# A change to a kernel

A Trainium2 kernel in raw Bass. Each change is traced through the code before it is run; then its result is given, and at the end why.

## The inputs

From the reference program:

~~~python
D_MODEL = 1024
BATCH = 1
SEQ = 256
DEPTH = 2
GRID_W = 64
HEAD_DIM = 64
Q_BLOCK = 128
NORM_EPS = 1e-6
NEG_INF = -1e30
ROPE_THETA = 500000.0
PARTIAL_ROPE_DIM = HEAD_DIM // 4
GQA_Q_HEADS = 8
GQA_KV_HEADS = 2
GQA_GROUP = GQA_Q_HEADS // GQA_KV_HEADS
AXIAL_THETA = 10000.0
MLA_HEADS = 8
MLA_Q_RANK = 256
MLA_KV_RANK = 128
MLA_NOPE_DIM = 64
MLA_ROPE_DIM = 32
MLA_V_DIM = 64
MLA_ROPE_THETA = 10000.0
AB_SPLITS = (GQA_Q_HEADS * HEAD_DIM,
             GQA_Q_HEADS * HEAD_DIM + GQA_KV_HEADS * HEAD_DIM,
             GQA_Q_HEADS * HEAD_DIM + 2 * GQA_KV_HEADS * HEAD_DIM,
             GQA_Q_HEADS * HEAD_DIM + 2 * GQA_KV_HEADS * HEAD_DIM + MLA_Q_RANK,
             GQA_Q_HEADS * HEAD_DIM + 2 * GQA_KV_HEADS * HEAD_DIM + MLA_Q_RANK + MLA_KV_RANK)
AB_IN_WIDTH = AB_SPLITS[-1] + MLA_ROPE_DIM
AB_OUT_WIDTH = GQA_Q_HEADS * HEAD_DIM + MLA_HEADS * MLA_V_DIM
DIL_CONFIGS = ((128, 1), (512, 4), (2048, 16))
DIL_GROUPS = len(DIL_CONFIGS)
D_FF = 3584
def setup_inputs(seed: int = 0) -> dict:
    key = jax.random.key(seed)
    ks = list(jax.random.split(key, 32))
    counter = [0]
    def nk():
        counter[0] += 1
        return ks[counter[0] - 1]
    def w(shape, fan_in):
        return jax.random.normal(nk(), shape, jnp.float32) * (fan_in ** -0.5)
    def g(shape):
        return 1.0 + 0.05 * jax.random.normal(nk(), shape, jnp.float32)
    D = D_MODEL
    return {
        'x': jax.random.normal(nk(), (BATCH, SEQ, D), jnp.float32),
        'p': jax.random.normal(nk(), (DEPTH, BATCH, SEQ, PLE_DIM), jnp.float32),
        'mix_pre_g': g((DEPTH, D)),
        'mix_post_g': g((DEPTH, D)),
        'ffn_pre_g': g((DEPTH, D)),
        'ffn_post_g': g((DEPTH, D)),
        'ple_w_proj': w((DEPTH, PLE_DIM, D), PLE_DIM),
        'ple_gate_norm_g': g((DEPTH, D)),
        'ple_w_gate': w((DEPTH, D, D), D),
        'ple_post_g': g((DEPTH, D)),
        'ab_w_in': w((N_EVEN, D, AB_IN_WIDTH), D),
        'gqa_q_norm_g': g((N_EVEN, HEAD_DIM)),
        'gqa_k_norm_g': g((N_EVEN, HEAD_DIM)),
        'mla_q_norm_g': g((N_EVEN, MLA_Q_RANK)),
        'mla_w_uq': w((N_EVEN, MLA_Q_RANK, MLA_HEADS * (MLA_NOPE_DIM + MLA_ROPE_DIM)), MLA_Q_RANK),
        'mla_kv_norm_g': g((N_EVEN, MLA_KV_RANK)),
        'mla_w_ukv': w((N_EVEN, MLA_KV_RANK, MLA_HEADS * (MLA_NOPE_DIM + MLA_V_DIM)), MLA_KV_RANK),
        'ab_w_out': w((N_EVEN, AB_OUT_WIDTH, D), AB_OUT_WIDTH),
        'ffn_w_gate': w((N_EVEN, D, D_FF), D),
        'ffn_w_up': w((N_EVEN, D, D_FF), D),
        'ffn_w_down': w((N_EVEN, D_FF, D), D_FF),
        'dil_w_qkv': w((N_ODD, D, DIL_IN_WIDTH), D),
        'dil_w_out': w((N_ODD, DIL_OUT_WIDTH, D), DIL_OUT_WIDTH),
        'moe_w_router': w((N_ODD, D, N_EXPERTS), D),
        'moe_w_gate': w((N_ODD, N_EXPERTS, D, D_FF_EXPERT), D),
        'moe_w_up': w((N_ODD, N_EXPERTS, D, D_FF_EXPERT), D),
        'moe_w_down': w((N_ODD, N_EXPERTS, D_FF_EXPERT, D), D_FF_EXPERT),
    }
def setup_inputs(seed=0):
    import zlib
    import numpy as np
    out = dict(_drawn_inputs(seed))
    spreads = {}
    factors = {}
    for name, (base, spread) in spreads.items():
        noise = np.random.default_rng([zlib.crc32(name.encode()), seed]).standard_normal(out[name].shape)
        drawn = base * np.exp(spread * noise) if base else spread * noise
        out[name] = __import__('jax').numpy.asarray(drawn.astype(out[name].dtype))
    for name, factor in factors.items():
        out[name] = (out[name] * factor).astype(out[name].dtype)
    return out
~~~

## The kernel

This version passes the check below. Parts that the changes do not touch are left out, as marked.

~~~python
from contextlib import ExitStack
import numpy as np
import concourse.bass as bass
from concourse import mybir
P = 128
F32 = mybir.dt.float32
F32R = mybir.dt.float32r
I32 = mybir.dt.int32
ACT = mybir.ActivationFunctionType
ALU = mybir.AluOpType
AX_X = mybir.AxisListType.X
SEQ, D = 256, 1024
T = SEQ // P
# ... lines 14 to 16 left out
HD = 64
NQ, NKV = 8, 2
ZQ, ZK, ZV, ZCQ, ZCKV, ZKR, ZW = 0, 512, 640, 768, 1024, 1152, 1184
MH, MN, MR = 8, 64, 32
MQ = MN + MR
# ... lines 22 to 24 left out
FC = 512
NFC = FF // FC
FT = FC // P
DH, DG = 8, 3
PD, PK = 256, 2
NE = 8
BANK = 512
# ... lines 32 to 35 left out
C_ABOUT, N_ABOUT = C_UKV + 1, 4
C_FFN, N_FFN = C_ABOUT + N_ABOUT, 6 * NFC
C_PLE0, N_PLE = C_FFN + N_FFN, 5
C_QKV, N_QKV = C_PLE0 + N_PLE, 18
C_DOUT, N_DOUT = C_QKV + N_QKV, 2
C_MOE = C_DOUT + N_DOUT
# ... lines 42 to 62 left out
def hybrid_encoder(nc, x, p, mix_pre_g, mix_post_g, ffn_pre_g, ffn_post_g, ple_w_proj, ple_gate_norm_g,
# ... lines 64 to 67 left out
    with ctx:
        def sb(name, shape, dt=F32):
            return ctx.enter_context(nc.sbuf_tensor(name, shape, dt))
        def sem(name):
            return ctx.enter_context(nc.semaphore(name))
        ps = ctx.enter_context(nc.psum_tensor("ps", [P, 8, BANK], F32))
        raw = sb("raw", [P, RAW, SLOT])
        whi = sb("whi", [P, SPLIT, SLOT], F32R)
        wlo = sb("wlo", [P, SPLIT, SLOT], F32R)
        h = sb("h", [P, T, D])
        xn = sb("xn", [P, T, D])
        xTh = sb("xTh", [P, KD, SEQ], F32R)
        xTl = sb("xTl", [P, KD, SEQ], F32R)
        gb = sb("gb", [P, 3, D])
        tab = sb("tab", [P, TAB_RES])
        gT = sb("gT", [P, 51])
# ... lines 84 to 90 stand in the diff
        hrs = sb("hrs", [P, T, 12])
        smax = sb("smax", [P, 3, T])
        snm = sb("snm", [P, 3, T])
        ssum = sb("ssum", [P, 3, T])
        srec = sb("srec", [P, 3, T])
        rt = sb("rt", [P, 10, T * NE])
        rs = sb("rs", [P, 8, T])
        posm = sb("posm", [P, T, JOBS])
        gate = sb("gate", [P, T, JOBS])
        full = sb("full", [P, NE])
        fulli = sb("fulli", [P, NE], I32)
        ARENA, FR_ARENA = 10752, 4096
        arena = sb("arena", [P, ARENA])
        fr_arena = sb("fr_arena", [P, FR_ARENA], F32R)
        taken = [0, 0]
        def carve(n, reset=None, fr=0):
            if reset is not None:
                taken[fr] = reset
            a = taken[fr]
            taken[fr] += n
            assert taken[fr] <= (ARENA, FR_ARENA)[fr]
            return (arena, fr_arena)[fr][:, a:a + n]
# ... lines 113 to 115 left out
        ident = table("ident")
        xf = xn[:, :, :].rearrange("p t n -> p (t n)")
# ... lines 118 to 120 left out
        zl = carve(T * (ZW - ZCQ)).rearrange("p (t n) -> p t n", t=T)
        zv = carve(T * NKV * HD).rearrange("p (t n) -> p t n", t=T)
        rows = carve(MH * MQ * T)
# ... lines 124 to 155 left out
        acc = carve(T * D).rearrange("p (t n) -> p t n", t=T)
        sel = carve(T * P).rearrange("p (t n) -> p t n", t=T)
        selg = carve(T * P).rearrange("p (t n) -> p t n", t=T)
        selT = carve(T * P).rearrange("p (t n) -> p t n", t=T)
        moetab = carve(3 * P)
        tri, ones, iota = (moetab[:, i * P:(i + 1) * P] for i in range(3))
        xr = carve(KD * SEQ).rearrange("p (k n) -> p k n", k=KD)
        xgh = carve(KD * P, 0, 1).rearrange("p (k n) -> p k n", k=KD)
        xgl = carve(KD * P, None, 1).rearrange("p (k n) -> p k n", k=KD)
# ... lines 165 to 171 stand in the diff
        grow_in = sem("grow_in")
        wr_in = sem("wr_in")
# ... lines 174 to 177 left out
        p_in = sem("p_in")
        slot_in = [sem(f"slot_in{i}") for i in range(RAW)]
# ... lines 180 to 192 stand in the diff
        xn_ok = sem("xn_ok")
        xn_tr = sem("xn_tr")
        xp_ok = sem("xp_ok")
        xh_ok = sem("xh_ok")
        xT_ok = sem("xT_ok")
# ... lines 198 to 202 left out
        ph_ok = sem("ph_ok")
        m_xgp = sem("m_xgp")
# ... lines 205 to 211 stand in the diff
        z_ok = sem("z_ok")
        hss_ok = sem("hss_ok")
        hrs_ok = sem("hrs_ok")
# ... lines 215 to 233 left out
        f_silu = sem("f_silu")
        f_u = sem("f_u")
        f_h = sem("f_h")
# ... lines 237 to 243 stand in the diff
        d_tr = sem("d_tr")
        dT_ok = sem("dT_ok")
# ... lines 246 to 254 left out
        m_xg = sem("m_xg")
# ... lines 256 to 264 left out
        m_acc = sem("m_acc")
# ... lines 266 to 280 left out
        for kind, c, half in FFN:
# ... lines 282 to 291 left out
        def load(eng, n, source, tiles, width, rounds=0):
            if n >= RAW:
                eng.wait_ge(split_ok, n - RAW + 1 + N_FFN * rounds)
# ... lines 295 to 298 left out
        def chunk_hi(act, n, rounds=0):
            act.wait_ge(slot_in[n % RAW], 16 * (n // RAW + 1) + 16 * (N_FFN // RAW) * rounds)
            if n >= SPLIT:
                act.wait_ge(chunk_used, n - SPLIT + 1 + N_FFN * rounds)
            w = width_of(n)
            act.activation(whi[:, n % SPLIT, 0:w], raw[:, n % RAW, 0:w], ACT.Copy).then_inc(whi_ok, 1)
        def chunk_lo(dve, n, rounds=0):
            dve.wait_ge(whi_ok, n + 1 + N_FFN * rounds)
# ... lines 307 to 309 left out
        def chunk(pe, n, tiles, width, rounds=0):
            pe.wait_ge(split_ok, n + 1 + N_FFN * rounds)
# ... lines 312 to 319 left out
        def used(eng, n, rounds=0):
            eng.wait_ge(chunk_used, n + 1 + N_FFN * rounds)
        Y_BEFORE = [0, 1, 2, 4, 5, 7]
        Y_CHUNK = {0: C_FFN - 1, 1: C_PLE0 - 1, 3: C_MOE - 1}
        def product(i, q):
            t, half = divmod(q, 2)
            if i == 4:
                return xr[:, 4 * half:4 * half + 4, t * P:(t + 1) * P]
            return xprod[:, q, :].rearrange("p (k n) -> p k n", k=4)
        def output_ready(eng, j, t):
            if j in Y_CHUNK and t:
                used(eng, Y_CHUNK[j])
            else:
                eng.wait_ge(y_ok, Y_BEFORE[j] + t + 1)
        def first_or_used(eng, s, count, n, second, rounds=0):
# ... lines 335 to 338 left out
        def gates_ready(eng, l, t):
            if l == 0 and t:
                used(eng, C_QKV - 1)
            else:
                eng.wait_ge(pl_mm, 2 * l - (1 if l else 0) + t + 1)
        def hidden_used(eng, r, c):
            used(eng, C_MOE - 1 if c < 2 else C_MOE + FFN_AT["d", c - 2, 1], r)
        def of(x, n):
            return x.unsqueeze(2).to_broadcast([P, x.shape[1], n])
        def bank(b, n=BANK):
            return ps[:, b, 0:n]
# ... lines 350 to 355 stand in the diff
        def probs(u):
            return (probs0 if u < N_U0 else probs1)[:, u % 3, :]
# ... lines 358 to 381 left out
        def _(pool):
# ... lines 383 to 389 left out
            pool.dma_start(grow[:, 0, :], rows_of(gqa_q_norm_g, HD)).then_inc(grow_in, 16)
            pool.dma_start(grow[:, 1, :], rows_of(gqa_k_norm_g, HD)).then_inc(grow_in, 16)
            for n, g in enumerate((mix_post_g, ffn_post_g, ple_post_g)):
                pool.dma_start(gb[:, n, :], rows_of(g[0:1, :], D)).then_inc(gb_in[n], 16)
            pool.dma_start(wr[:, :, :], kt_rows(moe_w_router[0])).then_inc(wr_in, 16)
            pool.wait_ge(oT_ok, N_U0 // 2)
            pool.dma_start(pe_rows, p[0, 0].rearrange("(p t) n -> p t n", t=T)).then_inc(p_in, 16)
            pool.wait_ge(h_ok, 2 * 3)
            for n, g in enumerate((mix_post_g, ffn_post_g, ple_post_g)):
                pool.dma_start(gb[:, n, :], rows_of(g[1:2, :], D)).then_inc(gb_in[n], 16)
# ... lines 400 to 402 left out
            pool.dma_start(moetab, tables[:, TAB_MOE:TAB_MASK]).then_inc(moetab_in, 16)
            pool.dma_start(pe_rows, p[1, 0].rearrange("(p t) n -> p t n", t=T)).then_inc(p_in, 16)
# ... lines 405 to 420 stand in the diff
            def pre(i):
                for t in range(T):
                    if i == 0:
# ... lines 424 to 432 stand in the diff
                    at = (slice(None), slice(4 * half, 4 * half + 4), slice(t * P, (t + 1) * P))
                    upper(xTh[at], product(i, q), xh_ok)
# ... lines 435 to 443 stand in the diff
                    if u >= 3:
                        act.wait_ge(pr_tr, u - 2)
                    s = GQA_SCALE if u < N_GQA else MLA_SCALE
                    for t in range(T):
                        last = act.activation(probs(u)[:, t * SEQ:(t + 1) * SEQ],
                                              ps[:, S_BANK[u % 3], t * SEQ:(t + 1) * SEQ], ACT.Exp,
                                              bias=snm[:, u % 3, t:t + 1], scale=s, accum_out=ssum[:, u % 3, t:t + 1])
                else:
                    last = act.activation(probs(u), probs(u), ACT.Exp, bias=snm[:, u % 3, 0:1],
                                          accum_out=ssum[:, u % 3, 0:1])
                last.then_inc(sc_exp, 1)
            def prT(u):
                act.wait_ge(pr_tr, u + 1)
                act.wait_ge(pv_mm, u)
                copy(prT_buf, bank(T_BANK[u % 2])).then_inc(prT_ok, 1)
            def attention(first, n, per):
                for i in range(n + 3):
# ... lines 461 to 464 left out
                    if i >= 3 and (i - 3) % per == per - 1:
                        u = first + i - 3
# ... lines 467 to 475 stand in the diff
                        first_or_used(act, f_g, f0 * NFC + c + 1, n0 + s, b, r)
                        if c:
                            act.wait_ge(fp_ok, f0 * 2 * NFC + 2 * c - 1 + b)
                        act.activation(sg[:, 2 * b:2 * b + 2, :].rearrange("p f n -> p (f n)"), bank(b),
                                       ACT.Silu).then_inc(f_silu, 1)
                if kind == "u" and half:
                    if c >= 2:
                        used(act, n0 + FFN_AT["d", c - 2, 1], r)
                    for b in range(2):
                        act.wait_ge(fp_ok, f0 * 2 * NFC + 2 * c + b + 1)
# ... lines 486 to 491 stand in the diff
            for t in range(T):
                first_or_used(act, z_mm, 1, C_UQ - 1, t)
                zb = ps[:, 3 * t:3 * t + 3, :]
                copy(zqk[:, t, 0:384], zb[:, 0, 0:384])
                copy(zqk[:, t, 384:ZV], zb[:, 1, 0:ZV - 384])
                copy(zv[:, t, :], zb[:, 1, ZV - 384:384])
# ... lines 498 to 514 stand in the diff
                first_or_used(act, up_mm, 1, C_UQ, t)
                copy(qm[:, t, :, :].rearrange("p h n -> p (h n)").rearrange("p (b n) -> p b n", b=2),
                     ps[:, 2 * t:2 * t + 2, 0:384], hrs[:, t, 10:11]).then_inc(up_ok, 1)
            ahead(C_UKV + 2)
            act.wait_ge(qk_tr, 3)
            for t in range(T):
                first_or_used(act, up_mm, 2, C_UKV, t)
                kv = pair(4 + 2 * t).rearrange("p (h n) -> p h n", h=MH)
                copy(km[:, t, :, 0:MN], kv[:, :, 0:MN], hrs[:, t, 11:12])
                copy(vm[:, t, :, :], kv[:, :, MN:], hrs[:, t, 11:12]).then_inc(up_ok, 1)
            ahead(C_UKV + 3)
            for b in range(4):
                act.wait_ge(m_tr, b + 1)
                copy(qmT[0:MQ, 2 * b:2 * b + 2, :].rearrange("p h n -> p (h n)"), ps[0:MQ, b, :]).then_inc(mqT_ok, 1)
# ... lines 529 to 548 stand in the diff
                n = C_QKV + 2 * c + 1
                ahead(n + 2)
                for t in range(T):
                    first_or_used(act, dz_mm, c + 1, n, t)
                    src = bank(2 * (c % 2) + t)
                    if kind == 2:
                        copy(dv[:, g, t, :], src).then_inc(dz_ok, 1)
                    else:
# ... lines 557 to 559 left out
                        copy(xn[:, t, (qi % 2) * 512:(qi % 2) * 512 + 512], src).then_inc(dz_ok, 1)
# ... lines 561 to 565 left out
            act.activation(rs[:, 5, :], rs[:, 4, :], ACT.Exp).then_inc(r_eg, 1)
# ... lines 567 to 574 left out
            def expert(r):
                for j, (kind, c, half) in enumerate(FFN):
                    chunk_hi(act, C_MOE + j + 2, r)
                    if (kind, half) == ("g", 1):
                        used(act, C_MOE + j, r)
                        act.wait_ge(m_h, r * NFC + c + 1)
                        act.activation(msg, bank(0), ACT.Silu).then_inc(m_silu, 1)
# ... lines 582 to 585 left out
                for half in range(2):
# ... lines 587 to 591 left out
                    copy(ysb[:, half * BANK:(half + 1) * BANK], bank(4 + half)).then_inc(m_ysb, 1)
                for s in (f_silu, fh_ok):
                    act.sem_inc(s, 2 * NFC)
            def full_expert(r):
                act.wait_ge(m_xg, r * 2 + 3)
# ... lines 597 to 604 left out
            with act.Fori(0, NE) as e:
                many = act.value_load(fulli[0:1, bass.ds(e, 1)], min_val=0, max_val=1)
                with act.If(many > 0):
                    full_expert(e)
# ... lines 609 to 618 stand in the diff
            post(5, lambda t: xn[:, t, :])
        @block.vector
        def _(dve):
            steps = [0]
            def link(ins):
                steps[0] += 1
                ins.then_inc(dve_step, 1)
                dve.wait_ge(dve_step, steps[0])
            ahead = Ahead(chunk_lo, dve)
            def lower(out, whole, hi, ok):
# ... lines 629 to 636 stand in the diff
                    dve.wait_ge(xh_ok, 4 * i + q + 1)
                    at = (slice(None), slice(4 * half, 4 * half + 4), slice(t * P, (t + 1) * P))
                    lower(xTl[at], product(i, q), xTh[at], xT_ok)
                for q in range(4):
# ... lines 641 to 647 stand in the diff
                if i == 4:
                    return rest
                rest(3)
            def post(j, y):
# ... lines 652 to 662 stand in the diff
                dve.tensor_tensor(a, rows_, cos, ALU.mult)
                lo, hi = slice(0, half), slice(half, 2 * half)
                dve.tensor_tensor(b[..., lo], rows_[..., hi], sin[..., lo], ALU.mult)
                link(dve.tensor_tensor(b[..., hi], rows_[..., lo], sin[..., hi], ALU.mult))
                return dve.tensor_tensor(out, a, b, ALU.add)
            def maxes(u):
                dve.wait_ge(sc_mm, u + 1)
                b = u % 3
                if u < N_U0:
                    s = GQA_SCALE if u < N_GQA else MLA_SCALE
                    link(dve.tensor_reduce(smax[:, b, :], bank(S_BANK[b]).rearrange("p (t n) -> p t n", t=T), AX_X, ALU.max))
                    dve.tensor_scalar(snm[:, b, :], smax[:, b, :], -s, None, ALU.mult).then_inc(sc_max, 1)
                else:
                    if u >= N_U0 + 3:
                        dve.wait_ge(pr_tr, u - 2)
                    link(dve.tensor_tensor_reduce(out=probs(u), in0=bank(S_BANK[b]), in1=mask[:, u % T, :],
                                                  scale=HD ** -0.5, scalar=-3e38, op0=ALU.add, op1=ALU.max,
                                                  accum_out=smax[:, b, 0:1]))
                    dve.tensor_scalar(snm[:, b, 0:1], smax[:, b, 0:1], -1.0, None, ALU.mult).then_inc(sc_max, 1)
# ... lines 682 to 691 left out
            def attention(first, n, per):
                for i in range(n + 3):
# ... lines 694 to 697 left out
                    if i >= 3 and (i - 3) % per == per - 1:
                        u = first + i - 3
# ... lines 700 to 717 stand in the diff
                    for b in range(2):
                        dve.wait_ge(f_silu, f0 * 2 * NFC + 2 * c + b + 1)
                        first_or_used(dve, f_u, f0 * NFC + c + 1, n0 + s, b, r)
                        if c:
                            dve.wait_ge(f_h, f0 * 2 * NFC + 2 * c)
                        dve.tensor_tensor(hp[:, 2 * b:2 * b + 2, :].rearrange("p f n -> p (f n)"),
                                          sg[:, 2 * b:2 * b + 2, :].rearrange("p f n -> p (f n)"),
                                          bank(2 + b), ALU.mult).then_inc(fp_ok, 1)
# ... lines 726 to 731 left out
            dve.memset(eps[:, :], EPS).then_inc(eps_ok, 1)
# ... lines 733 to 747 left out
            link(q)
            pre(0)
            ahead(C_UQ + 1)
            for t in range(T):
                dve.wait_ge(lat_tr, t + 1)
                dve.tensor_tensor(lat[:, :, t * P:(t + 1) * P], bank(6 + t, 3 * P).rearrange("p (k n) -> p k n", k=3),
                                  of(gT[:, 48:51], P), ALU.mult).then_inc(lp_ok, 1)
            dve.wait_ge(z_ok, T)
            sq = xf[:, 0:T * ZV].rearrange("p (t n) -> p t n", t=T)
# ... lines 757 to 769 stand in the diff
                    n = heads * HD
                    src = zqk[:, t, first:first + n]
                    v5 = "p (h a f n) -> p h a f n"
                    cos = rot[:, 2 * i, t:t + 1, :].to_broadcast([P, heads, HD])
# ... lines 774 to 776 left out
                    dve.tensor_tensor(sa[:, 0:n].rearrange("p (h n) -> p h n", h=heads),
                                      src.rearrange("p (h n) -> p h n", h=heads), cos, ALU.mult)
# ... lines 779 to 783 left out
                    if t == 0 and i == 0:
                        dve.wait_ge(hrs_ok, 1)
# ... lines 786 to 795 left out
            for t in range(T):
                dve.wait_ge(qk_tr, t + 1)
                dve.tensor_copy(qT[:, :, t * P:(t + 1) * P], bank(t).rearrange("p (c n) -> p c n", c=4)).then_inc(qkT_ok, 1)
            dve.wait_ge(qk_tr, 3)
            dve.tensor_copy(kT.rearrange("p j n -> p (j n)"), bank(2)).then_inc(qkT_ok, 1)
# ... lines 801 to 809 left out
            link(rotate(kro, zl[:, :, ZKR - ZCQ:], mlC, mlS, MR // 2, ka, kb))
            dve.tensor_copy(km[:, :, :, MN:], kro.unsqueeze(2).to_broadcast(hb)).then_inc(mrow_ok, 1)
            ahead(C_UKV + 3)
            for b in range(4):
                dve.wait_ge(m_tr, 4 + b + 1)
                dve.tensor_copy(kmT[0:MQ, 2 * b:2 * b + 2, :].rearrange("p h n -> p (h n)"), ps[0:MQ, 4 + b, :]).then_inc(mkT_ok, 1)
# ... lines 816 to 832 stand in the diff
            da, db = (dtmp[:, i, 0:256].rearrange("p (t h n) -> p t h n", t=T, h=DH) for i in range(2))
            def dil_T(qi):
                g, kind = divmod(qi, 2)
                for t in range(T):
                    dve.wait_ge(d_tr, 2 * qi + t + 1)
                    dve.tensor_copy((dq, dk)[kind][:, g, :, t * P:(t + 1) * P],
                                    bank(4 + 2 * (qi % 2) + t).rearrange("p (c n) -> p c n", c=4)).then_inc(dT_ok, 1)
# ... lines 840 to 874 left out
            dve.tensor_tensor(rt[:, 6, :], rt[:, 2, :], rt[:, 5, :], ALU.add).then_inc(r_mask, 1)
# ... lines 876 to 899 left out
            def gathered(r):
                for half in range(2):
                    dve.wait_ge(m_ga, r * 2 + half + 2)
                    dve.wait_ge(m_xg, r * 2 + 1)
                    a = GAIN["ffn"] + KD + 4 * half
                    dve.tensor_tensor(xgp[:, 4 * half:4 * half + 4, :], bank(6 + half).rearrange("p (k n) -> p k n", k=4),
                                      of(gT[:, a:a + 4], P), ALU.mult).then_inc(m_xgp, 1)
# ... lines 907 to 913 left out
            def expert(r):
                for j, (kind, c, half) in enumerate(FFN):
# ... lines 916 to 918 left out
                    if (kind, half) == ("u", 1):
# ... lines 920 to 922 left out
                        dve.tensor_tensor(mh[:, c % 2, :], msg, bank(1), ALU.mult).then_inc(m_h, 1)
                        if c == 1:
                            dve.wait_ge(m_st, r + 2)
                            dve.wait_ge(m_sc, r * 4 + 1)
                            dve.tensor_copy(selT.rearrange("p t n -> p (t n)"), bank(3, T * P)).then_inc(m_sT, 1)
# ... lines 928 to 932 left out
                for half in range(2):
                    for t in range(T):
                        dve.wait_ge(m_sc, r * 4 + 2 * half + t + 2)
                        dve.wait_ge(m_acc, r * 4 + 1)
                        part = acc[:, t, half * BANK:(half + 1) * BANK]
                        dve.tensor_tensor(part, bank(3 - t), part, ALU.add).then_inc(m_acc, 1)
                for s in (fp_ok, f_h):
                    dve.sem_inc(s, 2 * NFC)
            def full_expert(r):
# ... lines 942 to 946 left out
                dve.wait_ge(m_acc, r * 4 + 1)
                for t in range(T):
# ... lines 949 to 952 left out
                    dve.scalar_tensor_tensor(out=acc[:, t, :], in0=pair(6 - 2 * t), scalar=gate[:, t, bass.ds(r, 1)],
                                             in1=acc[:, t, :], op0=ALU.mult, op1=ALU.add).then_inc(m_acc, 2)
# ... lines 955 to 968 left out
            with dve.Fori(0, NE) as e:
                many = dve.value_load(fulli[0:1, bass.ds(e, 1)], min_val=0, max_val=1)
                with dve.If(many > 0):
                    full_expert(e)
                with dve.If(many < 1):
# ... lines 974 to 979 stand in the diff
            post(5, lambda t: xn[:, t, :])
        @block.tensor
        def _(pe):
            def mm(out_, lhsT, rhs, start, stop):
                return pe.matmul(out_, lhsT, rhs, start=start, stop=stop)
            def pre(i):
                for t in range(T):
                    pe.wait_ge(xn_ok, 2 * i + t + 1)
# ... lines 988 to 994 stand in the diff
                pe.matmul(out_, lh, rl, start=start, stop=False, skip_group_check=True)
# ... lines 996 to 999 left out
            def rows_by(n, tiles, width, banks, b0, lhs, first, last, done=None, r=0, b1=None):
                w = chunk(pe, n, tiles, width, r)
# ... lines 1002 to 1043 left out
            def values(u):
# ... lines 1045 to 1053 left out
                else:
                    hh, t = divmod(u - N_U0, T)
                    o = 64 * (hh % 2)
                    for j, (g, k) in enumerate(((0, 0), (0, 1), (1, t), (2, t))):
                        q = mm(ps[o:o + 64, o_bank(u), t * P:(t + 1) * P], dv[:, g, k, hh * HD:(hh + 1) * HD],
                               prT_buf[:, j * P:(j + 1) * P], j == 0, j == 3)
                q.then_inc(pv_mm, 1)
            def attention(first, n):
                for i in range(n + 3):
                    if i < n:
                        scores(first + i)
                    if i >= 3:
# ... lines 1066 to 1079 stand in the diff
                        for k in range(PK):
# ... lines 1081 to 1086 stand in the diff
                        for j, (a, b) in enumerate(HALVES):
                            for k in range(2):
                                q = mm3(ps[:, 4 + 2 * t + j, :], at(xT, 2 * i + k, slice(t * P, (t + 1) * P)),
                                        at(w, k, slice(a, b)), i == 0 and k == 0, i == 3 and k == 1)
                        if i == 3 and (l or t == 0):
                            q.then_inc(pl_mm, 1)
                    if i < 3 or l == 0:
                        q.then_inc(chunk_used, 1)
            def ffn_step(n0, s, kind, c, half, r, f0, banks, done):
# ... lines 1096 to 1103 left out
                if half == 0 and c:
                    pe.wait_ge(f_silu if kind == "g" else fp_ok, f0 * 2 * NFC + 2 * c)
# ... lines 1106 to 1118 left out
            pe.transpose(ps[:, 7, 0:51], small, tab[0:51, 0:51]).then_inc(gt_tr, 1)
            pre(0)
            pe.wait_ge(xT_ok, 4)
# ... lines 1122 to 1147 left out
            for src, b0 in ((qm, 0), (km, 4)):
                for b in range(4):
                    for hh in (0, 1):
                        for t in range(T):
                            q = pe.transpose(ps[0:MQ, b0 + b, hh * SEQ + t * P:hh * SEQ + (t + 1) * P], src[:, t, 2 * b + hh, :], ident)
# ... lines 1153 to 1157 left out
            for a in range(N_ABOUT):
                rows_by(C_ABOUT + a, 2, D, HALVES, 4, lhs_of(2 * a), a == 0, a == N_ABOUT - 1, y_ok if a == N_ABOUT - 1 else None)
# ... lines 1160 to 1168 stand in the diff
                g, kind = divmod(c, 3)
                for half in range(2):
                    n = C_QKV + 2 * c + half
# ... lines 1172 to 1211 left out
            mm(ps[:, 5, 2 * NE:3 * NE], ones, chose[1], False, True).then_inc(r_pos, 1)
# ... lines 1213 to 1221 left out
            def hidden_T(r, c):
                pe.wait_ge(m_h, r * NFC + c + 2)
                pe.wait_ge(m_ht, r * NFC + c + 1)
                if c == 0:
                    pe.wait_ge(m_acc, r * 4 + 1)
# ... lines 1227 to 1229 left out
            def expert(r):
                for j, (kind, c, half) in enumerate(FFN):
# ... lines 1232 to 1249 left out
                    else:
                        w = chunk(pe, n, 4, FC, r)
                        if half == 0:
                            if (kind, c) == ("g", 0):
                                pe.wait_ge(m_xg, r * 2 + 3)
# ... lines 1255 to 1259 left out
                    if (kind, c, half) == ("g", 1, 1):
                        pe.wait_ge(m_sT, r + 1)
                        pe.wait_ge(m_acc, r * 4 + 1)
# ... lines 1263 to 1268 left out
                for half in range(2):
                    pe.wait_ge(m_ysb, r * 2 + half + 2)
                    for t in range(T):
                        if half:
                            pe.wait_ge(m_acc, r * 4 + t + 2)
                        mm(bank(3 - t), selT[:, t, :], ysb[:, half * BANK:(half + 1) * BANK], True, True).then_inc(m_sc, 1)
                for s in (f_g, f_u):
                    pe.sem_inc(s, NFC)
            def full_expert(r):
# ... lines 1278 to 1280 left out
                pe.wait_ge(m_xg, r * 2 + 3)
                for s, (kind, c, half) in enumerate(FFN):
                    if (kind, c, half) == ("u", 0, 0):
                        pe.wait_ge(m_ht, r * NFC + 1)
                        pe.wait_ge(m_acc, r * 4 + 1)
# ... lines 1286 to 1290 left out
                pe.wait_ge(m_acc, r * 4 + 3)
# ... lines 1292 to 1294 left out
            pe.wait_ge(xT_ok, 4 * 4 + 4)
            with pe.Fori(0, NE) as e:
                many = pe.value_load(fulli[0:1, bass.ds(e, 1)], min_val=0, max_val=1)
                with pe.If(many > 0):
# ... lines 1299 to 1306 stand in the diff
    def angles(pos, dim, theta):
        inv = np.power(f(theta), -(np.arange(0, dim, 2, dtype=f) / f(dim)))
# ... lines 1309 to 1311 left out
    def put(at, v):
        v = np.asarray(v, f).reshape(P, -1)
        out[:, at:at + v.shape[1]] = v
# ... lines 1315 to 1347 left out
        args.append(nc.dram_tensor(name, a.shape, mybir.dt.from_np(a.dtype), kind="ExternalInput").ap())
# ... lines 1349 to 1352 left out
~~~

## The check

Each version is built for the chip and then run in the instruction-level simulator with its race detector on. The run must end, and the outputs must be finite and agree with the reference within bounds. A version can fail by a data race, a semaphore race, a deadlock, NaN or inf, wrong values, a read of memory that it has not written, or a refusal by the build. The simulator fills memory that was never written with NaN and refuses most reads of bytes that still belong to an earlier tile.

## Change 1, to the kernel above

~~~diff
--- before.py
+++ after.py
@@ -84,7 +84,7 @@
         wr = sb("wr", [P, KD, NE])
         eps = sb("eps", [P, 1])
         ss = sb("ss", [P, T])
-        ssl = sb("ssl", [P, T])
+        pss = sb("pss", [P, T])
         rstd = sb("rstd", [P, T])
         prstd = sb("prstd", [P, T])
         hss = sb("hss", [P, T, 12])
@@ -165,7 +165,7 @@
         mhTh = carve(2 * BANK, None, 1).rearrange("p (b n) -> p b n", b=2)
         mhTl = carve(2 * BANK, None, 1).rearrange("p (b n) -> p b n", b=2)
         pe_rows = carve(T * PD, ARENA - T * PD).rearrange("p (t n) -> p t n", t=T)
-        pTh = carve(PK * SEQ, 0, 1).rearrange("p (k n) -> p k n", k=PK)
+        pTh = carve(PK * SEQ, FT * SEQ, 1).rearrange("p (k n) -> p k n", k=PK)
         pTl = carve(PK * SEQ, None, 1).rearrange("p (k n) -> p k n", k=PK)
         tab_in = sem("tab_in")
         gain_in = sem("gain_in")
@@ -180,13 +180,13 @@
         whi_ok = sem("whi_ok")
         split_ok = sem("split_ok")
         chunk_used = sem("chunk_used")
-        eps_ok = sem("eps_ok")
         acc_zero = sem("acc_zero")
         mqT_ok = sem("mqT_ok")
         mkT_ok = sem("mkT_ok")
         out_done = sem("out_done")
         dve_step = sem("dve_step")
         act_step = sem("act_step")
+        eps_ok = sem("eps_ok")
         gt_tr = sem("gt_tr")
         gt_ok = sem("gt_ok")
         rstd_ok = sem("rstd_ok")
@@ -205,7 +205,6 @@
         m_xgh = sem("m_xgh")
         m_hth = sem("m_hth")
         y_ok = sem("y_ok")
-        ysq_ok = sem("ysq_ok")
         prstd_ok = sem("prstd_ok")
         h_ok = sem("h_ok")
         z_mm = sem("z_mm")
@@ -237,7 +236,7 @@
         p_tr = sem("p_tr")
         pT_ok = sem("pT_ok")
         pl_mm = sem("pl_mm")
-        pl_exp = sem("pl_exp")
+        pl_gate = sem("pl_gate")
         dz_mm = sem("dz_mm")
         dz_ok = sem("dz_ok")
         dr_ok = sem("dr_ok")
@@ -350,6 +349,7 @@
         def pair(b):
             return ps[:, b:b + 2, :].rearrange("p b n -> p (b n)")
         GAIN = {"mix": 0, "ffn": 16, "ple": 32, "mla": 48}
+        PRE_BANK = (0, 0, 4, 0, 0, 4)
         PRE = [("mix", 0), ("ffn", 0), ("ple", 0), ("mix", 1), ("ffn", 1), ("ple", 1)]
         N_GQA, N_U0, N_U = NQ, NQ + MH, NQ + MH + T * DH
         S_BANK, T_BANK = (0, 1, 6), (2, 3)
@@ -405,16 +405,18 @@
             pool.memset(acc, 0.0).then_inc(acc_zero, 1)
         @block.scalar
         def _(act):
+            def copy(out, in_, scale=1.0):
+                return act.activation(out, in_, ACT.Copy, scale=scale)
             steps = [0]
             def link(ins):
                 steps[0] += 1
                 ins.then_inc(act_step, 1)
                 act.wait_ge(act_step, steps[0])
-            def copy(out, in_, scale=1.0):
-                return act.activation(out, in_, ACT.Copy, scale=scale)
-            def scales(out, total, width, ok, inputs_ok=None):
-                link(act.activation(ssl[:, :], total, ACT.Ln, bias=eps[:, 0:1], scale=1.0 / width))
-                act.activation(out, ssl[:, :], ACT.Exp, scale=-0.5).then_inc(ok, 1)
+            def mean_square(scratch, rows, mean):
+                return act.activation(scratch, rows, ACT.Square, scale=rows.shape[-1] ** -0.5, accum_out=mean)
+            def inverse_root(out, mean, ok):
+                link(act.activation(out, mean, ACT.Ln, bias=eps[:, 0:1]))
+                act.activation(out, out, ACT.Exp, scale=-0.5).then_inc(ok, 1)
             ahead = Ahead(chunk_hi, act)
             def upper(out, in_, ok):
                 copy(out, in_).then_inc(ok, 1)
@@ -424,9 +426,8 @@
                         act.wait_ge(x_in, 16)
                     else:
                         act.wait_ge(h_ok, 2 * (i - 1) + t + 1)
-                    q = act.activation(xn[:, t, :], h[:, t, :], ACT.Square, accum_out=ss[:, t:t + 1])
-                link(q)
-                scales(rstd[:, :], ss[:, :], D, rstd_ok)
+                    link(mean_square(xn[:, t, :], h[:, t, :], ss[:, t:t + 1]))
+                    inverse_root(rstd[:, t:t + 1], ss[:, t:t + 1], rstd_ok)
                 for q in range(4):
                     t, half = divmod(q, 2)
                     act.wait_ge(xp_ok, 4 * i + q + 1)
@@ -435,9 +436,8 @@
             def post(j, y):
                 for t in range(T):
                     output_ready(act, j, t)
-                    act.activation(arena[:, t * D:(t + 1) * D], y(t), ACT.Square, accum_out=ss[:, t:t + 1]).then_inc(ysq_ok, 1)
-                act.wait_ge(ysq_ok, 2 * j + 2)
-                scales(prstd[:, :], ss[:, :], D, prstd_ok)
+                    link(mean_square(arena[:, t * D:(t + 1) * D], y(t), pss[:, t:t + 1]))
+                    inverse_root(prstd[:, t:t + 1], pss[:, t:t + 1], prstd_ok)
             def exps(u):
                 act.wait_ge(sc_max, u + 1)
                 if u < N_U0:
@@ -467,9 +467,14 @@
                         act.wait_ge(pv_mm, u + 1)
                         upper(xTh[:, (u - first) // per, :], bank(o_bank(u), SEQ), oh_ok)
             def ple(l):
+                act.preload_act_table_set("sigmoid_and_others")
                 for t in range(T):
                     gates_ready(act, l, t)
-                    act.activation(xn[:, t, :], pair(4 + 2 * t), ACT.Exp, scale=-1.0).then_inc(pl_exp, 1)
+                    act.activation(xn[:, t, :], pair(4 + 2 * t), ACT.Sigmoid).then_inc(pl_gate, 1)
+                act.preload_act_table_set("natural_log_exp_and_others")
+            def embedding_hi(l):
+                act.wait_ge(p_tr, l + 1)
+                upper(pTh.rearrange("p k n -> p (k n)"), bank(0), ph_ok)
             def ffn_step(n0, s, kind, c, half, r, f0):
                 if kind == "g" and half:
                     for b in range(2):
@@ -486,6 +491,7 @@
                         upper(hTh[:, c % 2, 2 * b:2 * b + 2, :], hp[:, 2 * b:2 * b + 2, :], fh_ok)
             for s in (m_silu, m_hth, m_ysb, m_xgh):
                 act.sem_inc(s, 1)
+            act.preload_act_table_set("natural_log_exp_and_others")
             act.wait_ge(eps_ok, 1)
             pre(0)
             ahead(C_UQ + 1)
@@ -498,17 +504,13 @@
                 copy(zl[:, t, :], zb[:, 2, 0:ZW - ZCQ]).then_inc(z_ok, 1)
             act.wait_ge(z_ok, T)
             for t in range(T):
-                act.activation(xf[:, 1280:1536], zl[:, t, 0:256], ACT.Square, accum_out=hss[:, t, 10:11])
-                q = act.activation(xf[:, 1536:1664], zl[:, t, 256:384], ACT.Square, accum_out=hss[:, t, 11:12])
-                link(q)
+                mean_square(xf[:, 1280:1536], zl[:, t, 0:256], hss[:, t, 10:11])
+                link(mean_square(xf[:, 1536:1664], zl[:, t, 256:384], hss[:, t, 11:12]))
             for t in range(T):
                 act.wait_ge(lp_ok, t + 1)
                 upper(latTh[:, :, t * P:(t + 1) * P], lat[:, :, t * P:(t + 1) * P], lh_ok)
             act.wait_ge(hss_ok, 1)
-            for a, b, width in ((0, 10, HD), (10, 11, 256), (11, 12, 128)):
-                q = act.activation(hrs[:, :, a:b], hss[:, :, a:b], ACT.Ln, bias=eps[:, 0:1], scale=1.0 / width)
-            link(q)
-            act.activation(hrs[:, :, :], hrs[:, :, :], ACT.Exp, scale=-0.5).then_inc(hrs_ok, 1)
+            inverse_root(hrs[:, :, :], hss[:, :, :], hrs_ok)
             act.wait_ge(hrs_ok, 1)
             ahead(C_UQ + 2)
             for t in range(T):
@@ -529,20 +531,18 @@
             attention(0, N_U0, 2)
             ahead(C_FFN + 1)
             post(0, lambda t: pair(4 + 2 * t))
-            ahead(C_FFN + 2)
             pre(1)
             for s, step in enumerate(FFN):
                 ahead(C_FFN + s + 2)
                 ffn_step(C_FFN, s, *step, 0, 0)
+                if step == ("d", NFC - 1, 0):
+                    embedding_hi(0)
+                    act.preload_act_table_set("natural_log_exp_and_others")
             post(1, lambda t: pair(4 + 2 * t))
-            ahead(C_PLE0 + 2)
             pre(2)
-            act.wait_ge(p_tr, 1)
-            upper(pTh.rearrange("p k n -> p (k n)"), bank(4), ph_ok)
             ahead(C_QKV + 1)
             ple(0)
             post(2, lambda t: xn[:, t, :])
-            ahead(C_QKV + 2)
             pre(3)
             for c in range(9):
                 g, kind = divmod(c, 3)
@@ -609,10 +609,11 @@
                 with act.If(many < 1):
                     expert(e)
                 gathered_hi(e + 1)
+            act.wait_ge(m_xg, 2 * NE + 3)
+            embedding_hi(1)
+            act.preload_act_table_set("natural_log_exp_and_others")
             post(4, lambda t: acc[:, t, :])
             pre(5)
-            act.wait_ge(p_tr, 2)
-            upper(pTh.rearrange("p k n -> p (k n)"), bank(4), ph_ok)
             for i in range(2, N_PLE):
                 chunk_hi(act, C_MOE + i, NE)
             ple(1)
@@ -629,8 +630,8 @@
                 dve.tensor_tensor(out, whole, hi.bitcast(F32), ALU.subtract).then_inc(ok, 1)
             def pre(i):
                 kind, l = PRE[i]
-                dve.wait_ge(rstd_ok, i + 1)
-                for t in range(T):
+                for t in range(T):
+                    dve.wait_ge(rstd_ok, 2 * i + t + 1)
                     dve.tensor_scalar(xn[:, t, :], h[:, t, :], rstd[:, t:t + 1], None, ALU.mult).then_inc(xn_ok, 1)
                 def rest(q):
                     t, half = divmod(q, 2)
@@ -641,7 +642,7 @@
                     t, half = divmod(q, 2)
                     dve.wait_ge(xn_tr, 4 * i + q + 1)
                     a = GAIN[kind] + KD * l + 4 * half
-                    dve.tensor_tensor(product(i, q), bank(q).rearrange("p (k n) -> p k n", k=4),
+                    dve.tensor_tensor(product(i, q), bank(PRE_BANK[i] + q).rearrange("p (k n) -> p k n", k=4),
                                       of(gT[:, a:a + 4], P), ALU.mult).then_inc(xp_ok, 1)
                     if q and i != 4:
                         rest(q - 1)
@@ -652,11 +653,12 @@
                 g, l = j % 3, j // 3
                 dve.wait_ge(gb_in[g], 16 * (l + 1))
                 for t in range(T):
-                    dve.wait_ge(ysq_ok, 2 * j + t + 1)
-                    q = dve.tensor_tensor(xn[:, t, :], y(t), gb[:, g, :], ALU.mult)
-                link(q)
-                dve.wait_ge(prstd_ok, j + 1)
-                for t in range(T):
+                    if j in Y_CHUNK:
+                        output_ready(dve, j, t)
+                    else:
+                        dve.wait_ge(prstd_ok, 2 * j + t + 1)
+                    link(dve.tensor_tensor(xn[:, t, :], y(t), gb[:, g, :], ALU.mult))
+                    dve.wait_ge(prstd_ok, 2 * j + t + 1)
                     dve.scalar_tensor_tensor(out=h[:, t, :], in0=xn[:, t, :], scalar=prstd[:, t:t + 1],
                                              in1=h[:, t, :], op0=ALU.mult, op1=ALU.add).then_inc(h_ok, 1)
             def rotate(out, rows_, cos, sin, half, a, b):
@@ -700,18 +702,17 @@
                         dve.wait_ge(oh_ok, oT_before(u) + 1)
                         tile = (u - first) // per
                         lower(xTl[:, tile, :], bank(o_bank(u), SEQ), xTh[:, tile, :], oT_ok)
+            def embedding_lo(l):
+                dve.wait_ge(ph_ok, l + 1)
+                lower(pTl.rearrange("p k n -> p (k n)"), bank(0), pTh.rearrange("p k n -> p (k n)"), pT_ok)
             def ple(l):
-                dve.wait_ge(ph_ok, l + 1)
-                lower(pTl.rearrange("p k n -> p (k n)"), bank(4), pTh.rearrange("p k n -> p (k n)"), pT_ok)
                 if l == 0:
                     ahead(C_QKV + 1)
                 else:
                     for i in range(2, N_PLE):
                         chunk_lo(dve, C_MOE + i, NE)
                 for t in range(T):
-                    dve.wait_ge(pl_exp, 2 * l + t + 1)
-                    link(dve.tensor_scalar(xn[:, t, :], xn[:, t, :], 1.0, None, ALU.add))
-                    link(dve.reciprocal(xn[:, t, :], xn[:, t, :]))
+                    dve.wait_ge(pl_gate, 2 * l + t + 1)
                     dve.tensor_tensor(xn[:, t, :], pair(2 * t), xn[:, t, :], ALU.mult).then_inc(y_ok, 1)
             def ffn_step(n0, s, kind, c, half, r, f0):
                 if kind == "u" and half:
@@ -757,13 +758,13 @@
             link(dve.tensor_tensor(sq, zqk, zqk, ALU.mult))
             for t in range(T):
                 q = dve.tensor_reduce(hss[:, t, 0:10], sq[:, t, :].rearrange("p (h n) -> p h n", h=10), AX_X, ALU.add)
-            q.then_inc(hss_ok, 1)
+            link(q)
+            dve.tensor_scalar(hss[:, :, 0:10], hss[:, :, 0:10], 1.0 / HD, None, ALU.mult).then_inc(hss_ok, 1)
             for t in range(T):
                 dve.wait_ge(lh_ok, t + 1)
                 at = (slice(None), slice(None), slice(t * P, (t + 1) * P))
                 lower(latTl[at], lat[at], latTh[at], lat_ok)
             ahead(C_UQ + 2)
-            dve.wait_ge(hss_ok, 1)
             sa, sb_ = probs0[:, 0, :], probs0[:, 1, :]
             for t in range(T):
                 for first, heads, i in ((ZQ, NQ, 0), (ZK, NKV, 1)):
@@ -816,17 +817,16 @@
             attention(0, N_U0, 2)
             ahead(C_FFN + 1)
             post(0, lambda t: pair(4 + 2 * t))
-            ahead(C_FFN + 2)
             pre(1)
             for s, step in enumerate(FFN):
                 ahead(C_FFN + s + 2)
                 ffn_step(C_FFN, s, *step, 0, 0)
+                if step == ("d", NFC - 1, 0):
+                    embedding_lo(0)
             post(1, lambda t: pair(4 + 2 * t))
-            ahead(C_PLE0 + 2)
             pre(2)
             ple(0)
             post(2, lambda t: xn[:, t, :])
-            ahead(C_QKV + 2)
             pre(3)
             dC = table("diC").rearrange("p (t n) -> p t n", t=T).unsqueeze(2).to_broadcast([P, T, DH, 16])
             dS = table("diS").rearrange("p (t n) -> p t n", t=T).unsqueeze(2).to_broadcast([P, T, DH, 16])
@@ -974,6 +974,7 @@
                     expert(e)
             dve.wait_ge(m_acc, NE * 4 + 1)
             dve.sem_inc(y_ok, 2)
+            embedding_lo(1)
             post(4, lambda t: acc[:, t, :])
             pre(5)
             ple(1)
@@ -988,7 +989,7 @@
                     for half in range(2):
                         for k in range(4):
                             a = (4 * half + k) * P
-                            q = pe.transpose(ps[:, 2 * t + half, k * P:(k + 1) * P], xn[:, t, a:a + P], ident)
+                            q = pe.transpose(ps[:, PRE_BANK[i] + 2 * t + half, k * P:(k + 1) * P], xn[:, t, a:a + P], ident)
                         q.then_inc(xn_tr, 1)
             def mm3(out_, lhsT, rhs, start, stop):
                 (lh, ll), (rh, rl) = lhsT, rhs
@@ -1066,14 +1067,14 @@
                         values(first + i - 3)
                     if 2 <= i < n + 2:
                         transposes(first + i - 2)
-            def ple(l, n0, rounds=0):
+            def embedding_T(l):
                 pe.wait_ge(p_in, 16 * (l + 1))
                 for k in range(PK):
                     for t in range(T):
-                        q = pe.transpose(ps[:, 4, k * SEQ + t * P:k * SEQ + (t + 1) * P], pe_rows[:, t, k * P:(k + 1) * P], ident)
+                        q = pe.transpose(ps[:, 0, k * SEQ + t * P:k * SEQ + (t + 1) * P], pe_rows[:, t, k * P:(k + 1) * P], ident)
                 q.then_inc(p_tr, 1)
+            def embedding(l, n0, rounds=0):
                 pe.wait_ge(pT_ok, l + 1)
-                pe.wait_ge(xT_ok, 4 * (3 * l + 2) + 4)
                 w = chunk(pe, n0, PK, D, rounds)
                 for t in range(T):
                     for j, (a, b) in enumerate(HALVES):
@@ -1081,6 +1082,8 @@
                             q = mm3(ps[:, 2 * t + j, :], at((pTh, pTl), k, slice(t * P, (t + 1) * P)),
                                     at(w, k, slice(a, b)), k == 0, k == PK - 1)
                 q.then_inc(chunk_used, 1)
+            def embedding_gate(l, n0, rounds=0):
+                pe.wait_ge(xT_ok, 4 * (3 * l + 2) + 4)
                 for i in range(4):
                     w = chunk(pe, n0 + 1 + i, 2, D, rounds)
                     for t in range(T):
@@ -1160,9 +1163,13 @@
             pre(1)
             pe.wait_ge(xT_ok, 4 * 1 + 4)
             for s, step in enumerate(FFN):
+                if step == ("d", NFC - 1, 0):
+                    pe.wait_ge(f_silu, 2 * NFC)
+                    embedding_T(0)
                 ffn_step(C_FFN, s, *step, 0, 0, (4, 6), y_ok)
+            embedding(0, C_PLE0)
             pre(2)
-            ple(0, C_PLE0)
+            embedding_gate(0, C_PLE0)
             pre(3)
             pe.wait_ge(xT_ok, 4 * 3 + 4)
             for c in range(9):
@@ -1299,8 +1306,11 @@
                     full_expert(e)
                 with pe.If(many < 1):
                     expert(e)
+            embedding_T(1)
+            pe.wait_ge(m_acc, NE * 4 + 1)
+            embedding(1, C_MOE, NE)
             pre(5)
-            ple(1, C_MOE, NE)
+            embedding_gate(1, C_MOE, NE)
 def tables_of_shapes():
     f = np.float32
     tok = np.arange(SEQ).reshape(P, T)
~~~

### Trace

1. Hunks in order.
- `ssl` becomes `pss` [P, T]. `pTh`/`pTl` move to float `FT*SEQ` of `fr_arena`. `eps_ok` is declared later, `ysq_ok` goes, `pl_exp` becomes `pl_gate`, `PRE_BANK` is new.
- ACT: `scales` becomes `mean_square` plus `inverse_root`. `pre` and `post` produce `rstd`/`prstd` per t. `ple` uses Sigmoid with table preloads, and `embedding_hi` reads bank 0.
- ACT sequence: `hss` holds means, `embedding_hi(0)` sits inside the FFN and `embedding_hi(1)` after the experts. Some `ahead` calls go.
- DVE: per-t waits in `pre`/`post`, `PRE_BANK` in the product read, `embedding_lo`, no reciprocal in `ple`, a scaling of `hss`, and one `hss_ok` wait removed.
- PE: `ple` splits into `embedding_T` (bank 0), `embedding` (banks 0-3) and `embedding_gate` (banks 4-7). `pre` writes `PRE_BANK[i] + 2*t + half`.

2. Norm arithmetic. `scale=rows.shape[-1] ** -0.5` inside Square gives x²/n, so `accum_out` is the mean; for 1024 columns the scale is 1/32. Ln with bias `eps`, then Exp at -0.5, gives the same root as before. For `hss`, columns 10 and 11 come from widths 256 and 128 on ACT. Columns 0:10 come from DVE sums multiplied by `1.0 / HD`. All twelve columns are therefore means before `inverse_root(hrs, hss, hrs_ok)`, and `act.wait_ge(hss_ok, 1)` precedes it. The in-place Exp on `out` follows `link` on the Ln.

3. The removed DVE `hss_ok` wait: does anything now overtake the reduces? `link(q)` waits for the last reduce before the scaling. The following `sa`, `sb_` writes go to `probs0`, not to `hss`. ACT's reading of `hss` is behind `hss_ok`.

4. `rstd_ok` counts. `pre(0)` gives 1, 2; DVE waits `2*i + t + 1` = 1, 2. `pre(3)` gives 7, 8 and `pre(5)` gives 11, 12, matching. `prstd_ok` matches likewise: post(5) waits 11, 12. Can ACT overwrite `rstd[:, t]` while DVE reads the old one? ACT's `pre(i)` first waits `h_ok` at `2*(i-1)+t+1`, from a DVE post issued after the old read, with linked steps between. Can ACT overwrite `prstd`? post(j) follows ACT's `pre` that waited for both `h_ok` counts of post(j-1). `pss` separates post sums from `ss`.

5. `xn` in `pre`. ACT squares into `xn[:, t, :]` after the matching `h_ok`, whose instruction was DVE's last read of that row. `link` finishes it before `rstd_ok`, so DVE's scaled write comes later. Row 1 being squared while DVE writes row 0 touches separate bytes.

6. `post`. For j = 2 and 5, y is `xn`, and DVE overwrites it: `dve.wait_ge(prstd_ok, 2 * j + t + 1)` comes after ACT's linked Square, so that write is ordered. Post(4) takes the same wait. For j = 0, 1, 3 DVE uses `output_ready`. With j = 1: t = 0 waits `y_ok` ≥ 2, t = 1 waits chunk `C_PLE0 - 1` used. These are ACT's own conditions, so the producer is finished.

7. The removed `ysq_ok` had also kept DVE's PSUM read behind ACT's. Now, for posts 0 and 1, ACT reads `pair(4 + 2 * t)` in `mean_square` while DVE reads the same two banks in `tensor_tensor`; nothing orders them. The Trainium skill's PSUM page says two engines on one bank and quadrant at once collide, reads against reads included. No byte is written by either, so there is no read/write or write/write pair, and the values are order-independent. Whether the simulator's detector reports a bank shared by two readers is not shown. This stays the main open risk.

8. `pTh` placement. Offset 4*256 = 1024, so `pTh` is 1024-1535 and `pTl` 1536-2047, within 4096. With a `hTh` of [2, 4, 256] at the bottom of that arena, this would be its slot 1; the carving of `hTh` is left out. NFC = 7, so `("d", 6, 0)` reads slot 0 while slot 1 belongs to c = 5. ACT writes `pTh` only after `p_tr` ≥ 1. PE increments that in `embedding_T(0)`, issued at `("d", 6, 0)`, behind the c = 5 products; the TensorE page says matmuls complete in program order.

9. Bank 0 for layer 0. `pe.wait_ge(f_silu, 2 * NFC)` is 14, all Silu reads of banks 0 and 1 done. ACT reads bank 0, then DVE after `ph_ok`, then PE's `embedding` waits `pT_ok` ≥ 1. Thus the embedding products overwrite banks 0-3 after both readers. DVE's up-projection reads of banks 2 and 3 precede the hidden values that the last down products need.

10. Deadlock round the FFN tail? PE's `embedding(0, C_PLE0)` needs that chunk split before `pre(2)`. With s = 41, `ahead(C_FFN + 43)` is `ahead(C_PLE0 + 1)` on both engines, inside the loop and ahead of post(1). `Ahead` is left out, but the sibling `ahead(C_FFN + 1)` before the first FFN step is the same distance. `embedding_hi(0)` waits on transposes that PE issues without needing anything from it. No cycle appears.

11. Pre banks 4-7 for i = 2. PE waits `xn_ok` 5 and 6. Those follow DVE's post(1) reads, and `rstd_ok`, which ACT raises only after both of its post(1) reads. `embedding_gate` waits `xT_ok` = 12, so the product reads from banks 4-7 are finished. DVE's `ple` reads banks 0-3 after `pl_gate`, which follows `pl_mm`, later in PE order than the embedding. `pre(3)` writes banks 0-3 only after `xn_ok` from DVE.

12. Layer 1. `m_xg` begins at 1 and nine gathers of two give 19 = `2 * NE + 3`. ACT waits for it before `pTh` overwrites `xgl` (1024-2047). `embedding_T(1)` writes bank 0 without its own read wait: the last `m_silu` read is ahead of `m_h`, which `hidden_T` awaits; the full path's hidden values lie behind Silu too. Then `pe.wait_ge(m_acc, NE * 4 + 1)` = 33 covers DVE's reads of banks 2 and 3. DVE's `embedding_lo(1)` precedes post(4), so PE's `pT_ok` wait can be met before `pre(5)`. `p_in` needs 32, both loads counted; pool lines 400-402 are left out.

13. Sigmoid replaces 1/(1+exp(-x)), finite and equal within its table error. `pl_gate` reaches 2 then 4, matching DVE's `2 * l + t + 1`. The preload names `natural_log_exp_and_others` and `sigmoid_and_others` are sets the Trainium skill's ScalarE page lists. The builder method itself is not documented here.

14. Weighing: counts, bank hand-overs and arena reuse close. The riskiest new access is DVE's `y(t)` read beside ACT's in posts 0 and 1. `output_ready(dve, j, t)` orders it after PE's write, and two reads cannot change each other's bytes in the simulator's memory, though a strict bank check could still refuse it. The forecast is a pass, with a bank conflict as the leading alternative.

Verdict before the run: it passes the check (chance of passing: 62 in 100).

### Result

The version failed with a data race.

~~~text
PsumBankConflict: PSUM bank conflict (core 0): Activation READ(ps) and the earlier DVE READ(ps) both use PSUM bank 4, partitions 0-31, and nothing orders them: the earlier instruction is DVE instruction #175 and engine Activation is only synchronized with DVE instructions through #172.
Prior Instruction I-2413 : DVE TensorTensor wait:S[y_ok]>=1 out=[dt.float32@xn_set:[[2048, 128], [1, 1024]]] in=[dt.float32@ps_set+2048:[[4096, 128], [1, 1024]], dt.float32@gb_set:[[3072, 128], [1, 1024]]] op=AluOpType.mult  update:S[dve_step]++1
Current Instruction I-775 : ACT Activation wait:S[y_ok]>=1 out=[dt.float32@arena_set:[[10752, 128], [1, 1024]], dt.float32@pss_set:[[2, 128], [1, 1]]] in=[dt.float32@ps_set+2048:[[4096, 128], [1, 1024]], 0, 0.03125, 0] func=ActivationFunctionType.Square  update:S[act_step]++1
~~~

## Trying a fix

Step 7 found it: ACT I-775 and DVE I-2413, both waiting only `y_ok` >= 1, read bank 4 of `pair(4 + 2 * t)`. DVE's read needs a wait for ACT's linked Square; `prstd_ok` supplies it per row, also for posts 1 and 3, which take the same branch.

~~~diff
--- before.py
+++ after.py
@@ -654,10 +654,6 @@
                 dve.wait_ge(gb_in[g], 16 * (l + 1))
                 for t in range(T):
-                    if j in Y_CHUNK:
-                        output_ready(dve, j, t)
-                    else:
-                        dve.wait_ge(prstd_ok, 2 * j + t + 1)
+                    dve.wait_ge(prstd_ok, 2 * j + t + 1)
                     link(dve.tensor_tensor(xn[:, t, :], y(t), gb[:, g, :], ALU.mult))
-                    dve.wait_ge(prstd_ok, 2 * j + t + 1)
                     dve.scalar_tensor_tensor(out=h[:, t, :], in0=xn[:, t, :], scalar=prstd[:, t:t + 1],
                                              in1=h[:, t, :], op0=ALU.mult, op1=ALU.add).then_inc(h_ok, 1)
~~~

`prstd_ok` reaches 2 * j + t + 1 only after ACT has waited for the product and finished its linked Square, so both PE's write and ACT's read precede DVE's read. ACT's next row lies in two other banks. ACT never waits for DVE inside `post`, so no cycle arises. The remaining risk is a later fault this stop at post 0 hid, such as the moved embedding's arena reuse or its bank 0; the trace's counts there close, so a pass is likely. Chance of passing: 83 in 100.

The patched version passed the check.

The pass confirms that DVE's read now follows ACT's; it was not run on a chip. The patch cures the fault with more order than needed: `prstd_ok` also waits for Ln and Exp, so DVE's multiply no longer overlaps them, though a count on the Square would do. Post 3's input is left out, so its need is likely only. The forecast's "ACT never waits for DVE inside `post`" is false: posts 2, 4 and 5 wait for `y_ok`, which DVE raises, but before its own post, so no cycle arises.

## Why change 1 failed

The Trainium skill's PSUM page decides: two engines may not access one bank and quadrant together, reads included. In the starting kernel ACT's Square raised `ysq_ok`, and `dve.wait_ge(ysq_ok, 2 * j + t + 1)` held DVE's read behind it. On a chip that page reports `PSUM_COLLISION`, status 1004, and mostly wrong data for colliding readers, so overlap would do harm.

The trace in hindsight. Step 7 found the exact pair and quoted the rule with "reads against reads included", then kept it as an open risk because no byte is written. That excuse belongs to ordinary memory: by the cited page the hardware does not arbitrate, and colliding readers mostly get wrong data. The detector's behaviour was indeed "not shown", but the quoted rule was reason enough to expect a refusal.

Step 14 repeated the error with "two reads cannot change each other's bytes" and ranked the conflict below a pass. In step 6, "the producer is finished" orders PE against each reader, not the readers against each other. The patched version's pass agrees with the counts in steps 4, 10 and 12.

To carry over. When a change replaces one engine's wait on another with a shared wait on the producer, check whether both then read the same PSUM bank and quadrant: two unordered reads by VectorE and ScalarE are a bank conflict though neither writes.
